# A change to a kernel

A Trainium2 kernel in raw Bass. Each change is traced through the code before it is run; then its result is given, and at the end why.

## The inputs

From the reference program:

~~~python
D_MODEL = 1024
BATCH = 1
SEQ = 256
DEPTH = 1
MIX_WIDTH = D_MODEL
HEAD_DIM = 64
A_WIDTH = D_MODEL // 4
B_WIDTH = D_MODEL // 2
C_WIDTH = D_MODEL // 4
A_HEADS = A_WIDTH // HEAD_DIM
B_HEADS = B_WIDTH // HEAD_DIM
C_GROUPS = C_WIDTH // HEAD_DIM
IN_COLS = 2 * A_WIDTH + 3 * B_WIDTH + 2 * C_WIDTH
CHUNK = 128
MOBA_BLOCK = 256
MOBA_TOPK = 3
Q_BLK = 64
CONV_WIDTH = 31
MEM_LEN = 256
X_HEADS = 4
X_HEAD_DIM = D_MODEL // X_HEADS
D_FF = 4 * D_MODEL
EPS = 1e-6
DEPTH_2 = 2
N_MIXERS = 3
GRID_W = 64
Q_BLOCK = 128
D_FF_2 = 2816
FFN_RES = 0.5
DIFF_HEAD_DIM = 64
DIFF_HEADS = D_MODEL // (2 * DIFF_HEAD_DIM)
ROPE_THETA = 500000.0
ROPE_DIMS = DIFF_HEAD_DIM // 4
NA_HEAD_DIM = 64
NA_HEADS = D_MODEL // NA_HEAD_DIM
NA_WIN_H = 8
NA_WIN_W = 16
GQA_HEAD_DIM = 64
GQA_Q_HEADS = D_MODEL // GQA_HEAD_DIM
GQA_KV_HEADS = GQA_Q_HEADS // 4
AXIAL_THETA = 10000.0
N_A = len(range(0, DEPTH_2, N_MIXERS))
N_B = len(range(1, DEPTH_2, N_MIXERS))
_drawn_inputs = setup_inputs
def setup_inputs(seed=0):
    out = dict(first_inputs(seed))
    for name, value in second_inputs(seed + 1).items():
        if name != "x":
            out[name + "_2"] = value
    return out
def setup_inputs(seed=0):
    import zlib
    import numpy as np
    out = dict(_drawn_inputs(seed))
    spreads = {}
    factors = {'gate_ln_g': 10.465,
     'gate_ln_b': 21.841,
     'b_s': 16.519,
     'conv_gn_b': 12.221,
     'na_rpb_2': 5.675,
     'b_dw': 3.172,
     'conv_gn_g': 2.922,
     'diff_lambda_2': 2.835}
    for name, (base, spread) in spreads.items():
        noise = np.random.default_rng([zlib.crc32(name.encode()), seed]).standard_normal(out[name].shape)
        drawn = base * np.exp(spread * noise) if base else spread * noise
        out[name] = __import__('jax').numpy.asarray(drawn.astype(out[name].dtype))
    for name, factor in factors.items():
        out[name] = (out[name] * factor).astype(out[name].dtype)
    return out
~~~

## The kernel

This version passes the check below. Parts that the changes do not touch are left out, as marked.

~~~python
from contextlib import ExitStack
import numpy as np
import concourse.bass as bass
from concourse import mybir
F32 = mybir.dt.float32
F32R = mybir.dt.float32r
ACT = mybir.ActivationFunctionType
ALU = mybir.AluOpType
AX_X = mybir.AxisListType.X
P = 128
D = 1024
S = 256
KT = D // P
TT = S // P
EPS = 1e-6
NSLOT = 3
CH = 2048
FF1, FF2 = 4096, 2816
RELU_BLOCKS = FF1 // 256
GLU_BLOCKS = FF2 // 256
FAR = 1e30
C_MIX = 0
C_CROSS = C_MIX + 22
C_RELU = C_CROSS + 8
C_LAYER = C_RELU + 2 * RELU_BLOCKS
PER_LAYER = 2 * 3 * GLU_BLOCKS + 16
N_CHUNKS = C_LAYER + 2 * PER_LAYER
def c_layer(layer):
    c = C_LAYER + layer * PER_LAYER
    return c, c + 3 * GLU_BLOCKS, c + 3 * GLU_BLOCKS + 16
ATT = {
    "moba": dict(units=8, u0=0, e0=0, per_out=2, scale=0.125, parts=1, per_chunk=4, steps=10),
    "cross": dict(units=4, u0=8, e0=4, per_out=1, scale=1.0 / 16, parts=1, per_chunk=1, steps=6),
    "diff": dict(units=8, u0=12, e0=8, per_out=1, scale=0.125, parts=2, per_chunk=2, steps=11),
# ... lines 35 to 42 stand in the diff
    "near": "q0 k0 v0 q1 0 k1 1 v1 2 q2 3 k2 4 v2 5 6 q3 7 k3 8 v3 9 10 11 o0 12 o1 13 14 o2 15 16 17 o3",
}
STAGES = {"moba": (C_MIX, 0), "cross": (C_CROSS, 18), "diff": (c_layer(0)[1], 22), "near": (c_layer(1)[1], 34)}
def plan(kind):
    c, n = STAGES[kind]
    for word in PLAN[kind].split():
        if len(word) == 2 and word[0].isalpha():
            yield word[0], int(word[1]), c, n
            c += 1
            n += word[0] != "o"
        elif word.isdigit():
            yield "step", int(word), None, None
# ... lines 55 to 60 stand in the diff
    heads = []
    if s < a["units"]:
        heads += [(letter, s // a["per_chunk"]) for letter in "qk"]
# ... lines 64 to 69 stand in the diff
    q = np.arange(P)
    dist = np.zeros((P, TT, S), np.float32)
    for tt in range(TT):
        d = (tt * P + q)[:, None] - t[None, :]
        dist[:, tt] = np.where(d >= 0, d, FAR)
    ident = np.eye(P, dtype=np.float32)
# ... lines 76 to 82 left out
    for base in (0, 64):
# ... lines 84 to 92 left out
    window = np.tile(np.where(inside, 0.0, -FAR).astype(np.float32), (2, 1))
    return np.concatenate([ident, group, mean, rot, cos, sin, window, dist.reshape(P, -1)], axis=1)
TABLE_COLS = 4 * P + 2 * S + 64
def build(nc, w, table, out):
    with ExitStack() as ctx:
# ... lines 98 to 105 left out
        t1 = sb("t1", [P, TT, D])
        hT = (sb("hT_hi", [P, KT, S], F32R), sb("hT_lo", [P, KT, S], F32R))
        yT = (sb("yT_hi", [P, KT, S], F32R), sb("yT_lo", [P, KT, S], F32R))
# ... lines 109 to 112 left out
        big = sb("big", [P, 3 * CH])
# ... lines 114 to 119 left out
        bias = big[:, :].rearrange("p (h j c) -> p h j c", h=16, j=6)
        conv_in = qT[:, 4:7, :].rearrange("p a b -> p (a b)")[:, 0:2 * 286].rearrange("p (i t) -> p i t", i=2)
        b_mix = kT[:, 4:6, :]
        ln_g = kT[:, 6, :]
        ln_b = kT[:, 7, :]
        wsT = vv[:, 0, 512:1024].rearrange("p (h t) -> p h t", h=4)
        dist = vv[:, 1, 512:1024]
# ... lines 127 to 131 left out
        ws_raw = att_bias[:, 0, :].rearrange("p (h t) -> p h t", h=4)
        tab = sb("tab", [P, TABLE_COLS])
        ident = tab[:, 0:P]
# ... lines 135 to 139 left out
        window = tab[:, 4 * P + 2 * S:TABLE_COLS]
        par_rows = sb("par_rows", [68, P])
        par = sb("par", [P, 68])
        lam_rows = sb("lam_rows", [P, 4, 64])
        sub_gain = sb("sub_gain", [P, P])
# ... lines 145 to 153 left out
        hraw = t1[:, 0, 0:512]
        gate = t1[:, 0, 512:1024]
        rope_t = sb("rope_t", [P, 512])
        sub_dump = att_bias
        sub_out = sb("sub_out", [P, 2, S])
# ... lines 159 to 165 stand in the diff
        gains_in = [sem("gain_post_in"), sem("gain_pre_in")]
        x_in, mem_in, tab_in, small_in = sem("x_in"), sem("mem_in"), sem("tab_in"), sem("small_in")
        bias_in, out_done = sem("bias_in"), sem("out_done")
        masked, const_set = sem("ws_masked"), sem("const_set")
        par_T, par_ready = sem("par_transposed"), sem("par_ready")
        y_half, sq_post, r_post, t1_post, x_new = (sem(n) for n in ("y_half", "sq_post", "r_post", "t1_post", "x_new"))
        sq_pre, r_pre, normed, turned, h_hi, h_lo = (sem(n) for n in ("sq_pre", "r_pre", "normed", "turned", "h_hi", "h_lo"))
        b_evac = sem("b_evac")
        gate_done, hraw_done, hid_hi, hid_lo = (sem(n) for n in ("gate_done", "hraw_done", "hid_hi_done", "hid_lo_done"))
        s_ready, m_ready, e_ready, p_ready, t_ready, pt_ready, o_ready, o_hi, o_lo = (
# ... lines 176 to 179 left out
        v_centered, v_sq, v_r, v_normed, mix_ready, ya_raw, glu_ready, conv_done = (
            sem(n) for n in ("v_centered", "v_sq", "v_r", "v_normed", "mix_ready", "ya_raw", "glu_ready", "conv_done"))
        cm_ready, c_centered, c_sq, c_var, c_root, c_norm, c_silu, yc_hi, yc_lo, ya_hi, ya_lo = (
            sem(n) for n in ("conv_mean", "conv_centered", "conv_sq", "conv_var", "conv_root", "conv_norm",
                             "conv_silu", "yc_hi", "yc_lo", "ya_hi", "ya_lo"))
        lam_dot, lam_exp, lam_ready, bias_masked = sem("lam_dot"), sem("lam_exp"), sem("lam_ready"), sem("bias_masked")
# ... lines 186 to 193 left out
        def row_bcast(ap, n):
            return bass.AP(ap.tensor, ap.offset, [[0, P], [1, n]])
# ... lines 196 to 199 left out
        def b_bank(n):
            return ps[:, n % 2, :]
        def score_bank(kind, u, part):
            return ps[:, 4 + (part if kind == "diff" else u % 2), :]
        PT_BANK, OUT_BANK = 6, 7
        NORM_LAST = [C_CROSS - 1, C_RELU - 1, C_LAYER - 1]
        for layer in range(2):
            f1, c_att, f2 = c_layer(layer)
            NORM_LAST += [c_att - 1, f2 - 1, f2 + 3 * GLU_BLOCKS - 1]
        N_NORMS = len(NORM_LAST)
# ... lines 210 to 214 left out
        def wcols(m, c0, n, k0=0, kn=KT):
# ... lines 216 to 218 left out
        def _(sp):
            def load(c, src, dims=KT):
                slot = c % NSLOT if isinstance(c, int) else None
# ... lines 222 to 224 left out
            def load_in_loop(c0, i, per, j, src, dims=KT):
                slot = (c0 + j) % NSLOT
                sp.wait_ge(lo_done, i * per + (c0 + j - NSLOT + 1))
                sp.dma_start(raw[:, slot, :].rearrange("p (k n) -> p k n", k=dims), src).then_inc(landed[slot], 16)
            def load_pre_gain(n):
                if n:
                    sp.wait_ge(normed, TT * n)
                sp.dma_start(gain[:, 1, :], row_bcast(pre_gains[n], D)).then_inc(gains_in[1], 16)
            def load_gains(j):
                if j:
                    sp.wait_ge(t1_post, TT * j)
                sp.dma_start(gain[:, 0, :], row_bcast(post_gains[j], D)).then_inc(gains_in[0], 16)
                if j < N_NORMS - 1:
                    load_pre_gain(2 + j)
            def load_stage(kind, sources, norm):
# ... lines 240 to 266 stand in the diff
                                    o=(w["w_out"][0], 0)), 0)
            load_stage("cross", dict(q=(w["w_xq"][0], 0), o=(w["w_xo"][0], 0)), 1)
            up, down = w["w_ff1"][0], w["w_ff2"][0]
            load(C_RELU, wcols(up, 0, 256))
            with sp.Fori(0, (RELU_BLOCKS - 1) // 3) as i:
# ... lines 272 to 278 left out
            def gated(c0, which, layer, j):
                wg, wu, wd = (w[f"{which}_{n}_2"][layer] for n in ("wg", "wu", "wd"))
                load(c0, wcols(wg, 0, 256))
                load(c0 + 1, wcols(wu, 0, 256))
                with sp.Fori(0, GLU_BLOCKS - 1) as i:
                    load_in_loop(c0 + 2, i, 3, 0, wg[:, bass.ds(i * 256 + 256, 256)].rearrange("(k p) n -> p k n", p=P))
                    load_in_loop(c0 + 2, i, 3, 1, wu[:, bass.ds(i * 256 + 256, 256)].rearrange("(k p) n -> p k n", p=P))
                    load_in_loop(c0 + 2, i, 3, 2, wd[bass.ds(i * 256, 256), :].rearrange("(k p) n -> p k n", p=P), 2)
                load(c0 + 3 * GLU_BLOCKS - 1, wd[FF2 - 256:FF2, :].rearrange("(k p) n -> p k n", p=P), 2)
                load_gains(j)
            for layer, (kind, m_in, m_out) in enumerate((("diff", "diff_w_in_2", "diff_w_out_2"),
                                                         ("near", "na_w_in_2", "na_w_out_2"))):
                f1, c_att, f2 = c_layer(layer)
# ... lines 292 to 295 left out
            for t in range(TT):
                sp.wait_ge(x_new, TT * (N_NORMS - 1) + t + 1)
                sp.dma_start(out[0, t * P:(t + 1) * P, :], x[:, t, :]).then_inc(out_done, 16)
            sp.wait_ge(out_done, 16 * TT)
        @block.gpsimd
        def _(pool):
            link = linker(pool, pool_link)
# ... lines 303 to 333 stand in the diff
                pool.tensor_tensor(dst, dst, minus_half[:, 0:1], ALU.pow).then_inc(done, 1)
            def pre_norm(n):
# ... lines 336 to 338 left out
            def norm(j):
                for t in range(TT):
                    k = 32 + TT * j + t
                    inverse_root(rstd[:, k:k + 1], ssq[:, k:k + 1], sq_post, TT * j + t + 1, r_post)
                if j < N_NORMS - 1:
                    pre_norm(2 + j)
# ... lines 345 to 368 stand in the diff
            link = linker(act, act_link)
            def split(c):
                if c >= N_CHUNKS:
                    return
                slot = c % NSLOT
                act.wait_ge(landed[slot], 16 * (c // NSLOT + 1))
                if c >= NSLOT:
                    act.wait_ge(used, c - NSLOT + 1)
                act.copy(w_hi[:, slot, :], raw[:, slot, :]).then_inc(hi_done, 1)
            def split_in_loop(c, i, per):
                if isinstance(i, int):
                    return split(c + i * per)
                slot = c % NSLOT
                act.wait_ge(landed[slot], i * (16 * per // NSLOT) + 16 * (c // NSLOT + 1))
                act.wait_ge(used, i * per + (c - NSLOT + 1))
                act.copy(w_hi[:, slot, :], raw[:, slot, :]).then_inc(hi_done, 1)
            def squares(n, src, src_ready):
# ... lines 386 to 393 stand in the diff
                                   accum_out=ssq[:, k:k + 1]).then_inc(sq_pre, 1)
            def turned_hi(n, dst, bank=4):
                for b in range(4):
                    t, k0 = b // 2, 4 * (b % 2)
                    act.wait_ge(turned, 4 * n + b + 1)
                    act.copy(dst[0][:, k0:k0 + 4, t * P:(t + 1) * P],
                             ps[:, bank + b, :].rearrange("p (k s) -> p k s", k=4)).then_inc(h_hi, 1)
            def norm(j):
                for t in range(TT):
                    if t == 0:
                        act.wait_ge(y_half, j + 1)
                    else:
                        act.wait_ge(used, NORM_LAST[j] + 1)
                    k = 32 + TT * j + t
                    act.activation(t1[:, t, :], ps[:, 2 * t:2 * t + 2, :].rearrange("p a b -> p (a b)"), ACT.Square,
                                   scale=1.0 / 32, accum_out=ssq[:, k:k + 1]).then_inc(sq_post, 1)
# ... lines 410 to 415 stand in the diff
                if kind == "diff" and s >= 3:
                    u = s - 3
                    act.wait_ge(sub_turned, u + 1)
                    act.copy(yT[0][:, u, :], ps[:, OUT_BANK, 256:512]).then_inc(o_hi, 1)
                if s < n_units:
                    b = s % 2
                    act.wait_ge(m_ready, u0 + s + 1)
                    if s >= 2:
                        act.wait_ge(p_ready, u0 + s - 1)
                    for j in range(2 * parts):
                        if kind in ("moba", "near"):
                            src = att_bias[:, b, 256 * j:256 * j + 256]
                        else:
                            src = score_bank(kind, s, j // 2)[:, 256 * (j % 2):256 * (j % 2) + 256]
                        ins = act.activation(expd[:, b, 256 * j:256 * j + 256], src, ACT.Exp,
                                             bias=neg_top[:, b, j:j + 1], scale=1.0 if kind == "near" else a["scale"],
# ... lines 432 to 448 left out
                if kind == "diff" and 0 <= s - 2 < n_units:
                    u = s - 2
                    act.wait_ge(o_ready, u0 + u + 1)
                    if u >= 2:
                        act.wait_ge(sub_on, u - 1)
                    for t in range(TT):
                        if u or t:
                            act.wait_ge(sub_sq_done, TT * u + t)
                        act.activation(sub_dump[:, 0, 0:P], ps[:, OUT_BANK, t * P:(t + 1) * P], ACT.Square,
# ... lines 458 to 463 stand in the diff
                if name == "conv_out":
                    act.wait_ge(c_var, 1)
                    act.wait_ge(const_set, 2)
                    act.activation(glu_a, ps[:, 3, :], ACT.Sqrt, bias=eps_col[:, 0:1]).then_inc(c_root, 1)
                    act.wait_ge(c_norm, 1)
                    for i in range(2):
                        act.activation(glu_a[:, 256 * i:256 * i + 256], sig[:, 256 * i:256 * i + 256], ACT.Silu,
                                       scale=par[:, 64 + i:65 + i], bias=par[:, 66 + i:67 + i]).then_inc(c_silu, 1)
# ... lines 472 to 484 left out
            def product_out(kind, name, digit, n):
                bank = b_bank(n)
# ... lines 487 to 496 left out
                elif name in "vV":
                    dst = vv if name == "v" else vm
                    ins = act.copy(dst[:, :, 256 * digit:256 * digit + 256], bank.rearrange("p (t d) -> p t d", t=TT))
                else:
                    dst = {"q": qT, "k": kT, "K": kmT}[name]
                    ins = act.copy(dst[:, tiles, :], bank.rearrange("p (a s) -> p a s", a=2))
                ins.then_inc(b_evac, 1)
            def stage(kind):
                late = None
                for (name, digit, c, n), step_next in items(kind):
                    if name == "step":
                        attention_step(kind, digit)
                        if late is not None:
                            split(late)
                        late = None
                    elif c is None:
                        other_step(name)
                    else:
                        if name != "o":
                            act.wait_ge(used, c + 1)
# ... lines 517 to 530 stand in the diff
            norm(1)
            act.wait_ge(used, C_RELU + 1)
            act.activation(gate, ps[:, 4, :], ACT.Relu).then_inc(gate_done, 1)
            split(C_RELU + NSLOT)
            act.wait_ge(hraw_done, 1)
            act.copy(hid[0][:, :, :], hraw.rearrange("p (a s) -> p a s", a=2)).then_inc(hid_hi, 1)
            with act.Fori(0, (RELU_BLOCKS - 1) // 3) as i:
                for j in range(3):
                    c0 = C_RELU + 1
                    act.wait_ge(used, i * 6 + (c0 + 2 * j + 1))
                    act.wait_ge(hraw_done, i * 3 + (j + 1))
                    act.activation(gate, ps[:, 4, :], ACT.Relu).then_inc(gate_done, 1)
                    split_in_loop(c0 + NSLOT + 2 * j, i, 6)
                    act.wait_ge(used, i * 6 + (c0 + 2 * j + 2))
# ... lines 545 to 551 stand in the diff
                act.wait_ge(used, c0 + 1)
                act.activation(gate, ps[:, 4, :], ACT.Silu).then_inc(gate_done, 1)
                split(c0 + NSLOT)
                split(c0 + 1 + NSLOT)
                act.wait_ge(hraw_done, b0 + 1)
                act.copy(hid[0][:, :, :], hraw.rearrange("p (a s) -> p a s", a=2)).then_inc(hid_hi, 1)
                def step(i):
                    c = c0 + 2
                    act.wait_ge(used, i * 3 + (c + 1))
# ... lines 561 to 564 left out
                    act.wait_ge(used, i * 3 + (c + 3))
                    act.wait_ge(hraw_done, i + (b0 + 2))
                    act.copy(hid[0][:, :, :], hraw.rearrange("p (a s) -> p a s", a=2)).then_inc(hid_hi, 1)
                    split_in_loop(c + NSLOT + 2, i, 3)
# ... lines 569 to 575 stand in the diff
                norm(3 + 3 * layer)
                stage(kind)
                norm(4 + 3 * layer)
                gated(f2, 2 * layer + 1)
                norm(5 + 3 * layer)
        @block.vector
        def _(dve):
            link = linker(dve, dve_link)
            def split(c):
                if c >= N_CHUNKS:
                    return
                slot = c % NSLOT
                dve.wait_ge(hi_done, c + 1)
                dve.tensor_tensor(w_lo[:, slot, :], raw[:, slot, :], w_hi[:, slot, :],
                                  ALU.subtract).then_inc(lo_done, 1)
            def split_in_loop(c, i, per):
                if isinstance(i, int):
                    return split(c + i * per)
                slot = c % NSLOT
# ... lines 595 to 605 left out
            def turned_lo(n, dst, bank=4):
                for b in range(4):
                    t, k0 = b // 2, 4 * (b % 2)
                    dve.wait_ge(h_hi, 4 * n + b + 1)
                    part = (slice(None), slice(k0, k0 + 4), slice(t * P, (t + 1) * P))
                    dve.tensor_tensor(dst[1][part], ps[:, bank + b, :].rearrange("p (k s) -> p k s", k=4),
                                      dst[0][part], ALU.subtract).then_inc(h_lo, 1)
            def norm(j):
                for t in range(TT):
                    k = 32 + TT * j + t
                    dve.wait_ge(r_post, TT * j + t + 1)
                    if t == 0:
                        dve.wait_ge(gains_in[0], 16 * (j + 1))
                    dve.scalar_tensor_tensor(t1[:, t, :], ps[:, 2 * t:2 * t + 2, :].rearrange("p a b -> p (a b)"),
                                             rstd[:, k:k + 1], gain[:, 0, :], ALU.mult, ALU.mult).then_inc(t1_post, 1)
                    dve.wait_ge(t1_post, TT * j + t + 1)
                    dve.scalar_tensor_tensor(x[:, t, :], t1[:, t, :], half.get(j, 1.0), x[:, t, :],
                                             ALU.mult, ALU.add).then_inc(x_new, 1)
# ... lines 624 to 641 stand in the diff
                        acc = sig[:, 256 * i:256 * i + 256]
                        tap = par[:, 2 * k + i:2 * k + i + 1]
                        if k == 0:
                            dve.tensor_scalar(acc, conv_in[:, i, 0:S], tap, par[:, 62 + i:63 + i],
                                              ALU.mult, ALU.add).then_inc(conv_done, 1)
                        else:
                            dve.wait_ge(conv_done, 2 * (k - 1) + i + 1)
# ... lines 649 to 663 stand in the diff
                if name == "conv_out":
                    dve.wait_ge(c_root, 1)
                    link(dve.reciprocal(glu_a, glu_a))
                    dve.tensor_tensor(sig, sig, glu_a, ALU.mult).then_inc(c_norm, 1)
                    dve.wait_ge(yc_hi, 1)
# ... lines 669 to 675 stand in the diff
                                          ALU.subtract).then_inc(v_centered, 1)
                if name == "gate_scale":
                    for t in range(TT):
                        dve.wait_ge(v_r, t + 1)
                        link(dve.scalar_tensor_tensor(va[:, t, :], va[:, t, :], ln_s[:, 6 + t:7 + t], ln_g,
                                                      ALU.mult, ALU.mult))
                        dve.tensor_tensor(va[:, t, :], va[:, t, :], ln_b, ALU.add).then_inc(v_normed, 1)
# ... lines 683 to 700 left out
            def attention_step(kind, s, done_before, chunk_next):
# ... lines 702 to 761 left out
                def out_lo(u):
# ... lines 763 to 771 left out
                    else:
                        tile = (2 if kind == "moba" else 0) + e
                        tiles, src = slice(tile, tile + 1), bank[:, 0:256].rearrange("p (a s) -> p a s", a=1)
# ... lines 775 to 787 left out
            def stage(kind):
                late, done_before = None, False
                for (name, digit, c, n), step_next in items(kind):
                    if name == "step":
                        attention_step(kind, digit, done_before, not step_next)
                        done_before = not step_next
                        if late is not None:
                            split(late)
                        late = None
                    elif c is None:
# ... lines 798 to 804 stand in the diff
                dve.tensor_tensor(hid[1][:, :, :], hraw.rearrange("p (a s) -> p a s", a=2), hid[0][:, :, :],
                                  ALU.subtract).then_inc(hid_lo, 1)
            def rope(j):
                order = [d for name, d, _, _ in plan("diff") if name == "rot"].index(j)
                dst = (qT, kT)[j // 4][:, 2 * (j % 4):2 * (j % 4) + 2, :]
# ... lines 810 to 827 left out
            with dve.Fori(0, (RELU_BLOCKS - 1) // 3) as i:
                for j in range(3):
                    c = C_RELU + 1 + 2 * j
                    dve.wait_ge(gate_done, i * 3 + (j + 2))
                    dve.wait_ge(hid_lo, i * 3 + (j + 1))
                    dve.scalar_tensor_tensor(hraw, ps[:, 4, :], 0.0, gate,
                                             ALU.max, ALU.mult).then_inc(hraw_done, 1)
# ... lines 835 to 841 stand in the diff
                split(c0 + NSLOT)
                dve.wait_ge(gate_done, g0 + 1)
                dve.wait_ge(used, c0 + 2)
                dve.tensor_tensor(hraw, gate, ps[:, 5, :], ALU.mult).then_inc(hraw_done, 1)
                split(c0 + 1 + NSLOT)
                hidden_lo(b0 + 1)
                def step(i):
                    c = c0 + 2
                    split_in_loop(c + NSLOT, i, 3)
                    dve.wait_ge(gate_done, i + (g0 + 2))
                    dve.wait_ge(used, i * 3 + (c + 2))
                    dve.wait_ge(hid_lo, i + (b0 + 1))
                    dve.tensor_tensor(hraw, gate, ps[:, 5, :], ALU.mult).then_inc(hraw_done, 1)
                    split_in_loop(c + NSLOT + 1, i, 3)
                    hidden_lo(i + (b0 + 2))
                    split_in_loop(c + NSLOT + 2, i, 3)
# ... lines 858 to 864 stand in the diff
                norm(3 + 3 * layer)
                stage(kind)
                norm(4 + 3 * layer)
                gated(f2, 2 * layer + 1)
# ... lines 869 to 879 stand in the diff
                        ins = pe.matmul(o, lo, src[0][:, k, :], start=False, stop=(k == KT - 1))
                return ins
            def rows_product(src, tiles, slot, width, banks, first, last, half_sem=None):
                wh, wl = (m[:, slot, :].rearrange("p (k n) -> p k n", k=len(tiles)) for m in (w_hi, w_lo))
# ... lines 884 to 895 left out
            def turn(n, src=t1, bank=4):
                for t in range(TT):
                    pe.wait_ge(normed, TT * n + t + 1)
                    for b in range(2):
                        for k in range(4):
                            col = P * (4 * b + k)
                            ins = pe.transpose(ps[:, bank + 2 * t + b, k * P:(k + 1) * P], src[:, t, col:col + P],
                                               ident)
                        ins.then_inc(turned, 1)
            def attention_step(kind, s):
# ... lines 906 to 973 left out
                    turn_prob(s - 1)
# ... lines 975 to 980 stand in the diff
                if name == "conv_var":
                    pe.wait_ge(c_sq, 1)
                    pe.matmul(ps[:, 3, :], group_mean, glu_a, start=True, stop=True).then_inc(c_var, 1)
                if name == "mix":
# ... lines 985 to 992 left out
                if name == "rot":
                    order = [d for n, d, _, _ in plan("diff") if n == "rot"].index(digit)
                    chunk_n = [n for name, d, _, n in plan("diff") if name == "qk"[digit // 4] and d == digit % 4][0]
                    pe.wait_ge(b_evac, chunk_n + 1)
                    if order >= 2:
                        pe.wait_ge(rope_mul, order - 1)
                    for n in range(2):
# ... lines 1000 to 1006 stand in the diff
                    if name == "step":
                        pe.wait_ge(b_evac, products_of(kind, digit))
                        attention_step(kind, digit)
# ... lines 1010 to 1018 left out
                    if n >= 2:
                        pe.wait_ge(b_evac, n - 1)
                    src = yT if name in "KV" else hT
                    if name in "wvV":
# ... lines 1023 to 1029 stand in the diff
                if outs == 0:
                    pe.wait_ge(b_evac, n_last + 1)
                    if kind == "moba":
# ... lines 1033 to 1039 left out
                elif kind == "moba":
                    pe.wait_ge(o_lo, 2 * digit)
                elif kind == "cross":
                    pe.wait_ge(o_lo, ATT[kind]["e0"] + digit + 1)
                else:
                    pe.wait_ge(o_lo, ATT[kind]["e0"] + 2 * digit + 2)
                banks = [[ps[:, 2 * t + nb, :] for nb in range(2)] for t in range(TT)]
# ... lines 1047 to 1090 stand in the diff
                    pe.wait_ge(gate_done, i + (g0 + 1))
                    up(c, i, 3, 4)
# ... lines 1093 to 1099 stand in the diff
                    step(i, False)
# ... lines 1101 to 1116 stand in the diff
    from concourse.bass_utils import run_bass_kernel_spmd
    nc = bacc.Bacc("TRN2", target_bir_lowering=False, num_devices=1)
# ... lines 1119 to 1126 left out
    table = nc.dram_tensor("shape_tables", arrays["shape_tables"].shape, F32, kind="ExternalInput").ap()
# ... lines 1128 to 1131 left out
~~~

## The check

Each version is built for the chip and then run in the instruction-level simulator with its race detector on. The run must end, and the outputs must be finite and agree with the reference within bounds. A version can fail by a data race, a semaphore race, a deadlock, NaN or inf, wrong values, a read of memory that it has not written, or a refusal by the build. The simulator fills memory that was never written with NaN and refuses most reads of bytes that still belong to an earlier tile.

## Change 1, to the kernel above

~~~diff
--- before.py
+++ after.py
@@ -35,8 +35,9 @@
     "near": dict(units=16, u0=20, e0=16, per_out=2, scale=0.125, parts=1, per_chunk=4, steps=18),
 }
 PLAN = {
-    "moba": ("g0 a0 K0 glu K1 taps0 K2 taps1 K3 taps2 V0 taps3 V1 conv_mean V2 conv_var V3 conv_out "
-             "u0 w0 gate_norm q0 gate_scale k0 v0 mix q1 0 k1 1 v1 mix_out 2 3 o0 4 o3 5 6 o1 7 8 9 o2"),
+    "moba": ("g0 a0 mem glu consts u0 w0 gate_norm K0 taps0 K1 gate_scale taps1 K2 mix taps2 K3 mix_out taps3 "
+             "V0 taps4 V1 taps5 V2 taps6 V3 taps7 q0 conv_mean k0 conv_var v0 conv_out "
+             "0 q1 1 k1 2 v1 3 o0 4 o3 5 o1 6 7 8 9 o2"),
     "cross": "q0 q1 0 q2 1 q3 2 3 o0 4 o1 5 o2 o3",
     "diff": ("q0 k0 rot0 v0 rot4 lambda q1 0 k1 rot1 1 v1 rot5 q2 2 k2 rot2 3 v2 rot6 q3 4 k3 rot3 5 v3 rot7 "
              "6 o0 7 o1 8 o2 9 10 o3"),
@@ -55,6 +56,8 @@
         else:
             name = word.rstrip("0123456789")
             yield name, int(word[len(name):] or 0), None, None
+def product_number(kind, letter, digit):
+    return [n for name, d, _, n in plan(kind) if (name, d) == (letter, digit)][0]
 def products_of(kind, s):
     a = ATT[kind]
     number = {(name, digit): n for name, digit, _, n in plan(kind)}
@@ -64,6 +67,7 @@
     if s >= 2:
         heads.append(("v", (s - 2) // a["per_chunk"]))
     return 1 + max(number.get(head, 0) for head in heads)
+N_SMALL = 14
 LAM_INIT = 0.8 - 0.6 * float(np.exp(-0.3 * 0))
 def shape_tables():
     t = np.arange(S)
@@ -159,7 +163,7 @@
         gated_u = sub_out[:, :, :].rearrange("p a s -> p (a s)")
         sub_stat = sb("sub_stat", [P, 2, 4])
         eps_col = sb("eps_col", [P, 1])
-        mem_rows = big[:, 2 * CH:3 * CH].rearrange("p (t d) -> p t d", t=TT)
+        mem_rows = big[:, CH:2 * CH].rearrange("p (t d) -> p t d", t=TT)
         ps = ctx.enter_context(nc.psum_tensor("ps", [P, 8, 512], F32))
         landed = [sem(f"chunk_landed_{s}") for s in range(NSLOT)]
         hi_done, lo_done, used = sem("hi_done"), sem("lo_done"), sem("chunk_used")
@@ -240,27 +244,39 @@
                 for name, digit, c, _ in plan(kind):
                     if c is None:
                         continue
+                    if c == 2:
+                        load_small()
                     m, at = sources[name]
                     if name == "o":
                         load(c, m[256 * digit:256 * digit + 256, :].rearrange("(k p) n -> p k n", p=P), 2)
                     else:
                         load(c, wcols(m, at + 256 * digit, 256))
-                    if name == "q" and kind == "diff":
-                        load_bias(32 * digit, 32)
-                    if kind == "moba" and c == 2:
-                        load_pre_gain(1)
                 load_gains(norm)
-            def load_bias(p0, n):
-                sp.wait_ge(o_lo, ATT["diff"]["e0"])
-                rpb = w["na_rpb_2"]
-                for p in range(p0, p0 + n):
-                    r, c = p // 64, p % 64
-                    sp.dma_start(bias[p:p + 1], bass.AP(rpb.tensor, (5 - r) * 31 + 15 - c, [[465, 16], [31, 6], [1, 64]])
-                                 ).then_inc(bias_in, 16)
+            def load_small():
+                load_pre_gain(1)
+                sp.dma_start(mem_rows, w["mem"][0].rearrange("(t p) d -> p t d", p=P)).then_inc(mem_in, 16)
+                small = [
+                    (ws_raw, w["w_s"][0].rearrange("h t s -> t h s")),
+                    (par_rows[0:62, :], w["w_dw"][0].rearrange("k (i p) -> (k i) p", p=P)),
+                    (par_rows[62:64, :], w["b_dw"][0].rearrange("(i p) -> i p", p=P)),
+                    (par_rows[64:66, :], w["conv_gn_g"][0].rearrange("(i p) -> i p", p=P)),
+                    (par_rows[66:68, :], w["conv_gn_b"][0].rearrange("(i p) -> i p", p=P)),
+                    (sub_gain[:, :], row_bcast(w["diff_subln_2"][0], P)),
+                    (ln_g, row_bcast(w["gate_ln_g"][0], 256)),
+                    (ln_b, row_bcast(w["gate_ln_b"][0], 256)),
+                    (lam_rows[:, :, :].rearrange("p a b -> p (a b)"), row_bcast(w["diff_lambda_2"][0, 0], 256)),
+                    (dist, table[:, TABLE_COLS:TABLE_COLS + 512])]
+                bs = w["b_s"][0]
+                for odd in range(2):
+                    for c in range(TT):
+                        small.append((b_mix[64 * odd:64 * odd + 64, :, c * P:(c + 1) * P],
+                                      bass.AP(bs.tensor, bs.offset + odd * P, [[0, 64], [2 * P, 2], [1, P]])))
+                assert len(small) == N_SMALL
+                for dst, src in small:
+                    sp.dma_start(dst, src).then_inc(small_in, 16)
             sp.dma_start(x[:, :, :], w["x"][0].rearrange("(t p) d -> p t d", p=P)).then_inc(x_in, 16)
             load_pre_gain(0)
             sp.dma_start(tab[:, :], table[:, 0:TABLE_COLS]).then_inc(tab_in, 16)
-            sp.dma_start(mem_rows, w["mem"][0].rearrange("(t p) d -> p t d", p=P)).then_inc(mem_in, 16)
             w_in, w_xkv = w["w_in"][0], w["w_xkv"][0]
             load_stage("moba", dict(g=(w_in, 2304), a=(w_in, 2048), u=(w_in, 0), w=(w_in, 256), q=(w_in, 512),
                                     k=(w_in, 1024), v=(w_in, 1536), K=(w_xkv, 0), V=(w_xkv, D),
@@ -303,31 +319,13 @@
             pool.memset(minus_half[:, :], -0.5).then_inc(const_set, 1)
             pool.memset(eps_col[:, :], EPS).then_inc(const_set, 1)
             pool.memset(conv_in[:, :, 0:30], 0.0).then_inc(const_set, 1)
-            n = 0
-            for dst, src in (
-                (ws_raw, w["w_s"][0].rearrange("h t s -> t h s")),
-                (par_rows[0:62, :], w["w_dw"][0].rearrange("k (i p) -> (k i) p", p=P)),
-                (par_rows[62:64, :], w["b_dw"][0].rearrange("(i p) -> i p", p=P)),
-                (par_rows[64:66, :], w["conv_gn_g"][0].rearrange("(i p) -> i p", p=P)),
-                (par_rows[66:68, :], w["conv_gn_b"][0].rearrange("(i p) -> i p", p=P)),
-                (sub_gain[:, :], row_bcast(w["diff_subln_2"][0], P)),
-                (ln_g, row_bcast(w["gate_ln_g"][0], 256)),
-                (ln_b, row_bcast(w["gate_ln_b"][0], 256)),
-                (lam_rows[:, :, :].rearrange("p a b -> p (a b)"), row_bcast(w["diff_lambda_2"][0, 0], 256)),
-                (dist, table[:, TABLE_COLS:TABLE_COLS + 512]),
-            ):
-                pool.dma_start(dst, src).then_inc(small_in, 16)
-                n += 1
-            bs = w["b_s"][0]
-            for h in range(4):
-                for c in range(TT):
-                    pool.dma_start(b_mix[64 * (h % 2):64 * (h % 2) + 64, h // 2, c * P:(c + 1) * P],
-                                   bass.AP(bs.tensor, bs.offset + h * P, [[0, 64], [1, P]])).then_inc(small_in, 16)
-                    n += 1
-            assert n == 18
-            pool.wait_ge(small_in, 16 * 18)
-            pool.affine_select(out=ws_raw, in_=ws_raw, compare_op=ALU.is_ge, fill=0.0, base=0,
-                               pattern=[[0, 4], [-1, P]], channel_multiplier=1).then_inc(masked, 1)
+            def load_bias(p0, n):
+                pool.wait_ge(o_lo, ATT["diff"]["e0"])
+                rpb = w["na_rpb_2"]
+                for p in range(p0, p0 + n):
+                    r, c = p // 64, p % 64
+                    pool.dma_start(bias[p:p + 1], bass.AP(rpb.tensor, (5 - r) * 31 + 15 - c, [[465, 16], [31, 6], [1, 64]])
+                                 ).then_inc(bias_in, 16)
             def inverse_root(dst, src, ready, count, done):
                 pool.wait_ge(ready, count)
                 link(pool.tensor_scalar(dst, src, EPS, None, ALU.add))
@@ -345,24 +343,28 @@
             pool.wait_ge(const_set, 1)
             pre_norm(0)
             pre_norm(1)
+            pool.wait_ge(small_in, 16 * N_SMALL)
+            pool.affine_select(out=ws_raw, in_=ws_raw, compare_op=ALU.is_ge, fill=0.0, base=0,
+                               pattern=[[0, 4], [-1, P]], channel_multiplier=1).then_inc(masked, 1)
             for t in range(TT):
                 inverse_root(ln_s[:, 6 + t:7 + t], ln_s[:, 4 + t:5 + t], v_sq, t + 1, v_r)
             norm(0)
             norm(1)
+            load_bias(0, 64)
             norm(2)
+            load_bias(64, 64)
+            pool.wait_ge(bias_in, 16 * P)
+            for h in range(16):
+                pool.tensor_tensor(bias[:, h], bias[:, h],
+                                   window.rearrange("p (j c) -> p j c", j=1).broadcast_to([P, 6, 64]),
+                                   ALU.add).then_inc(bias_masked, 1)
             norm(3)
             for u in range(8):
                 pool.wait_ge(sub_sq_done, TT * (u + 1))
                 link(pool.tensor_scalar(sub_stat[:, u % 2, 2:4], sub_stat[:, u % 2, 0:2], EPS, None, ALU.add))
                 pool.tensor_tensor(sub_stat[:, u % 2, 2:4], sub_stat[:, u % 2, 2:4], minus_half[:, :],
                                    ALU.pow).then_inc(sub_r, 1)
-            norm(4)
-            pool.wait_ge(bias_in, 16 * P)
-            for h in range(16):
-                pool.tensor_tensor(bias[:, h], bias[:, h],
-                                   window.rearrange("p (j c) -> p j c", j=1).broadcast_to([P, 6, 64]),
-                                   ALU.add).then_inc(bias_masked, 1)
-            for j in range(5, N_NORMS):
+            for j in range(4, N_NORMS):
                 norm(j)
         @block.scalar
         def _(act):
@@ -386,8 +388,10 @@
                 for t in range(TT):
                     src_ready(t)
                     k = TT * n + t
-                    if n < 2:
-                        dump = big[:, n * CH + t * D:n * CH + (t + 1) * D]
+                    if n == 0:
+                        dump = t1[:, t, :]
+                    elif n == 1:
+                        dump = big[:, t * D:(t + 1) * D]
                     else:
                         dump = ps[:, 2 * t:2 * t + 2, :].rearrange("p a b -> p (a b)")
                     act.activation(dump, src[:, t, :], ACT.Square, scale=1.0 / 32,
@@ -410,6 +414,7 @@
                 if j < N_NORMS - 1:
                     squares(2 + j, x, lambda t: act.wait_ge(x_new, TT * j + t + 1))
                     turned_hi(2 + j, hT)
+                    split(NORM_LAST[j] + NSLOT)
             def attention_step(kind, s):
                 a = ATT[kind]
                 n_units, u0, per, parts = a["units"], a["u0"], a["per_out"], a["parts"]
@@ -458,6 +463,8 @@
                                        scale=P ** -0.5, accum_out=sub_stat[:, u % 2, t:t + 1]
                                        ).then_inc(sub_sq_done, 1)
             def other_step(name):
+                if name == "mem":
+                    turned_hi(1, yT)
                 if name == "conv_var":
                     act.wait_ge(c_centered, 1)
                     act.activation(glu_a, sig, ACT.Square).then_inc(c_sq, 1)
@@ -517,14 +524,14 @@
                             product_out(kind, name, digit, n)
                         if step_next:
                             late = c + NSLOT
-                        else:
+                        elif c not in NORM_LAST:
                             split(c + NSLOT)
-            for c in range(NSLOT):
-                split(c)
             squares(0, x, lambda t: act.wait_ge(x_in, 16))
+            turned_hi(0, hT)
+            split(0)
+            split(1)
             squares(1, mem_rows, lambda t: act.wait_ge(mem_in, 16))
-            turned_hi(0, hT)
-            turned_hi(1, yT, 0)
+            split(2)
             stage("moba")
             norm(0)
             stage("cross")
@@ -545,7 +552,6 @@
                     act.wait_ge(hraw_done, i * 3 + (j + 2))
                     act.copy(hid[0][:, :, :], hraw.rearrange("p (a s) -> p a s", a=2)).then_inc(hid_hi, 1)
                     split_in_loop(c0 + NSLOT + 2 * j + 1, i, 6)
-            split(C_LAYER - 1 + NSLOT)
             norm(2)
             def gated(c0, f):
                 b0 = RELU_BLOCKS + GLU_BLOCKS * f
@@ -569,7 +575,6 @@
                 with act.Fori(0, GLU_BLOCKS - 2) as i:
                     step(i)
                 step(GLU_BLOCKS - 2)
-                split(c0 + 3 * GLU_BLOCKS - 1 + NSLOT)
             for layer, kind in enumerate(("diff", "near")):
                 f1, c_att, f2 = c_layer(layer)
                 gated(f1, 2 * layer)
@@ -624,18 +629,13 @@
                 if j < N_NORMS - 1:
                     scale_rows(2 + j, x, t1)
                     turned_lo(2 + j, hT)
-            for c in range(NSLOT):
-                split(c)
-            dve.wait_ge(par_T, 1)
-            dve.tensor_copy(par[:, :], ps[:, 7, 0:68]).then_inc(par_ready, 1)
-            dve.wait_ge(par_T, 2)
-            dve.tensor_copy(wsT, ps[:, 6, :].rearrange("p (h t) -> p h t", h=4)).then_inc(par_ready, 1)
-            dve.wait_ge(small_in, 16 * 18)
-            dve.tensor_scalar(sub_gain[:, :], sub_gain[:, :], 1.0 - LAM_INIT, None, ALU.mult)
+                    split(NORM_LAST[j] + NSLOT)
             scale_rows(0, x, t1)
+            turned_lo(0, hT)
+            split(0)
+            split(1)
             scale_rows(1, mem_rows, mem_rows)
-            turned_lo(0, hT)
-            turned_lo(1, yT, 0)
+            split(2)
             def conv_taps(k0, k1):
                 for k in range(k0, k1):
                     for i in range(2):
@@ -649,15 +649,24 @@
                             dve.scalar_tensor_tensor(acc, conv_in[:, i, k:k + S], tap, acc,
                                                      ALU.mult, ALU.add).then_inc(conv_done, 1)
             def other_step(name, digit):
+                if name == "mem":
+                    turned_lo(1, yT)
+                if name == "consts":
+                    dve.wait_ge(par_T, 1)
+                    dve.tensor_copy(par[:, :], ps[:, 2, 0:68]).then_inc(par_ready, 1)
+                    dve.wait_ge(par_T, 2)
+                    dve.tensor_copy(wsT, ps[:, 3, :].rearrange("p (h t) -> p h t", h=4)).then_inc(par_ready, 1)
+                    dve.wait_ge(small_in, 16 * N_SMALL)
+                    dve.tensor_scalar(sub_gain[:, :], sub_gain[:, :], 1.0 - LAM_INIT, None, ALU.mult)
+                    dve.wait_ge(par_ready, 2)
                 if name == "glu":
                     dve.wait_ge(b_evac, 2)
                     dve.wait_ge(const_set, 3)
                     dve.tensor_tensor(conv_in[:, :, 30:30 + S], glu_a.rearrange("p (i s) -> p i s", i=2),
                                       sig.rearrange("p (i s) -> p i s", i=2), ALU.mult).then_inc(glu_ready, 1)
                     dve.wait_ge(glu_ready, 1)
-                    dve.wait_ge(par_ready, 2)
                 if name == "taps":
-                    conv_taps(8 * digit, min(8 * digit + 8, 31))
+                    conv_taps(4 * digit, min(4 * digit + 4, 31))
                 if name == "conv_mean":
                     dve.wait_ge(cm_ready, 1)
                     dve.tensor_tensor(sig, sig, ps[:, 2, :], ALU.subtract).then_inc(c_centered, 1)
@@ -669,7 +678,7 @@
                     dve.tensor_tensor(yT[1][:, 6:8, :], glu_a.rearrange("p (a s) -> p a s", a=2), yT[0][:, 6:8, :],
                                       ALU.subtract).then_inc(yc_lo, 1)
                 if name == "gate_norm":
-                    dve.wait_ge(b_evac, 12)
+                    dve.wait_ge(b_evac, product_number("moba", "w", 0) + 1)
                     link(dve.tensor_scalar(ln_s[:, 2:4], ln_s[:, 0:2], 1.0 / 256, None, ALU.mult))
                     for t in range(TT):
                         dve.tensor_scalar(va[:, t, :], va[:, t, :], ln_s[:, 2 + t:3 + t], None,
@@ -798,7 +807,7 @@
                         other_step(name, digit)
                     elif step_next:
                         late = c + NSLOT
-                    else:
+                    elif c not in NORM_LAST:
                         split(c + NSLOT)
             def hidden_lo(n):
                 dve.wait_ge(hid_hi, n)
@@ -835,7 +844,6 @@
                     split_in_loop(c + NSLOT, i, 6)
                     hidden_lo(i * 3 + (j + 2))
                     split_in_loop(c + 1 + NSLOT, i, 6)
-            split(C_LAYER - 1 + NSLOT)
             norm(2)
             def gated(c0, f):
                 b0 = g0 = RELU_BLOCKS + GLU_BLOCKS * f
@@ -858,7 +866,6 @@
                 with dve.Fori(0, GLU_BLOCKS - 2) as i:
                     step(i)
                 step(GLU_BLOCKS - 2)
-                split(c0 + 3 * GLU_BLOCKS - 1 + NSLOT)
             for layer, kind in enumerate(("diff", "near")):
                 f1, c_att, f2 = c_layer(layer)
                 gated(f1, 2 * layer)
@@ -869,11 +876,13 @@
                 norm(5 + 3 * layer)
         @block.tensor
         def _(pe):
-            def transposed_product(src, slot, bank):
+            def transposed_product(src, slot, bank, norm=None):
                 wh, wl = (m[:, slot, :].rearrange("p (k n) -> p k n", k=KT) for m in (w_hi, w_lo))
                 for n in range(2):
                     o = bank[:, 256 * n:256 * n + 256]
                     for k in range(KT):
+                        if norm is not None and n == 0 and k % 4 == 0:
+                            pe.wait_ge(h_lo, 4 * norm + 3 + k // 4)
                         hi, lo = wh[:, k, 128 * n:128 * n + 128], wl[:, k, 128 * n:128 * n + 128]
                         pe.matmul(o, hi, src[0][:, k, :], start=(k == 0), stop=False)
                         pe.matmul(o, hi, src[1][:, k, :], start=False, stop=False)
@@ -975,6 +984,15 @@
                 if 0 <= s - 2 < n_units:
                     weigh_values(s - 2)
             def other_step(kind, name, digit, n_done):
+                if name == "mem":
+                    turn(1, mem_rows)
+                if name == "consts":
+                    pe.wait_ge(small_in, 16 * N_SMALL)
+                    pe.transpose(ps[:, 2, 0:68], par_rows[:, :], ident[0:68, 0:68]).then_inc(par_T, 1)
+                    pe.wait_ge(masked, 1)
+                    for h in range(4):
+                        ins = pe.transpose(ps[:, 3, h * P:(h + 1) * P], ws_raw[:, h, :], ident)
+                    ins.then_inc(par_T, 1)
                 if name == "conv_mean":
                     pe.wait_ge(conv_done, 62)
                     pe.matmul(ps[:, 2, :], group_mean, sig, start=True, stop=True).then_inc(cm_ready, 1)
@@ -1000,7 +1018,7 @@
                         ins = pe.matmul(ps[:, 2 + order % 2, 256 * n:256 * n + 256], rot,
                                         (qT, kT)[digit // 4][:, 2 * (digit % 4) + n, :], start=True, stop=True)
                     ins.then_inc(rot_ready, 1)
-            def stage(kind):
+            def stage(kind, norm=None):
                 outs = 0
                 n_last = 0
                 for name, digit, c, n in plan(kind):
@@ -1023,7 +1041,8 @@
                         ins = rows_product(src, range(KT), c % NSLOT, 256,
                                            [[b_bank(n)[:, 256 * t:256 * t + 256]] for t in range(TT)], True, True)
                     else:
-                        ins = transposed_product(src, c % NSLOT, b_bank(n))
+                        after = norm if c == STAGES[kind][0] else 1 if (name, digit) == ("K", 0) else None
+                        ins = transposed_product(src, c % NSLOT, b_bank(n), after)
                     ins.then_inc(used, 1)
                     n_last = n
             def out_product(kind, digit, c, outs, n_last):
@@ -1047,44 +1066,33 @@
                 rows_product(yT, range(2 * digit, 2 * digit + 2), c % NSLOT, 512, banks, outs == 0, outs == 3,
                              y_half if outs == 3 else None).then_inc(used, 1)
             pe.wait_ge(tab_in, 16)
-            pe.wait_ge(masked, 1)
-            pe.transpose(ps[:, 7, 0:68], par_rows[:, :], ident[0:68, 0:68]).then_inc(par_T, 1)
-            for h in range(4):
-                ins = pe.transpose(ps[:, 6, h * P:(h + 1) * P], ws_raw[:, h, :], ident)
-            ins.then_inc(par_T, 1)
-            pe.wait_ge(par_ready, 2)
             turn(0)
-            turn(1, mem_rows, 0)
-            pe.wait_ge(h_lo, 8)
-            stage("moba")
+            stage("moba", 0)
             turn(2)
-            pe.wait_ge(h_lo, 12)
-            stage("cross")
+            stage("cross", 2)
             turn(3)
-            pe.wait_ge(h_lo, 16)
             def down(c, i, per, blocks, first, last):
                 pe.wait_ge(lo_done, i * per + (c + 1))
                 pe.wait_ge(hid_lo, blocks)
                 banks = [[ps[:, 2 * t + nb, :] for nb in range(2)] for t in range(TT)]
                 rows_product(hid, range(2), c % NSLOT, 512, banks, first, last,
                              y_half if last else None).then_inc(used, 1)
-            def up(c, i, per, bank):
+            def up(c, i, per, bank, norm=None):
                 pe.wait_ge(lo_done, i * per + (c + 1))
-                transposed_product(hT, c % NSLOT, ps[:, bank, :]).then_inc(used, 1)
+                transposed_product(hT, c % NSLOT, ps[:, bank, :], norm).then_inc(used, 1)
             def relu_steps(i, opens):
                 for j in range(3):
                     c = C_RELU + 1 + 2 * j
                     pe.wait_ge(hraw_done, i * 3 + (j + 1))
                     up(c, i, 6, 4)
                     down(c + 1, i, 6, i * 3 + (j + 1), opens and j == 0, False)
-            up(C_RELU, 0, 0, 4)
+            up(C_RELU, 0, 0, 4, 3)
             relu_steps(0, True)
             with pe.Fori(1, (RELU_BLOCKS - 1) // 3) as i:
                 relu_steps(i, False)
             down(C_LAYER - 1, 0, 0, RELU_BLOCKS, False, True)
             turn(4)
-            pe.wait_ge(h_lo, 20)
-            def gated(c0, f):
+            def gated(c0, f, norm):
                 b0 = g0 = RELU_BLOCKS + GLU_BLOCKS * f
                 def step(i, opens):
                     c = c0 + 2
@@ -1093,7 +1101,7 @@
                     pe.wait_ge(hraw_done, i + (b0 + 1))
                     up(c + 1, i, 3, 5)
                     down(c + 2, i, 3, i + (b0 + 1), opens, False)
-                up(c0, 0, 0, 4)
+                up(c0, 0, 0, 4, norm)
                 up(c0 + 1, 0, 0, 5)
                 step(0, True)
                 with pe.Fori(1, GLU_BLOCKS - 1) as i:
@@ -1101,16 +1109,13 @@
                 down(c0 + 3 * GLU_BLOCKS - 1, 0, 0, b0 + GLU_BLOCKS, False, True)
             for layer, kind in enumerate(("diff", "near")):
                 f1, c_att, f2 = c_layer(layer)
-                gated(f1, 2 * layer)
+                gated(f1, 2 * layer, 4 + 3 * layer)
                 turn(5 + 3 * layer)
-                pe.wait_ge(h_lo, 4 * (6 + 3 * layer))
-                stage(kind)
+                stage(kind, 5 + 3 * layer)
                 turn(6 + 3 * layer)
-                pe.wait_ge(h_lo, 4 * (7 + 3 * layer))
-                gated(f2, 2 * layer + 1)
+                gated(f2, 2 * layer + 1, 6 + 3 * layer)
                 if layer == 0:
                     turn(7)
-                    pe.wait_ge(h_lo, 32)
 _UNUSED = ("gqa_w_in_2", "gqa_w_out_2", "gqa_qk_norm_2")
 def kernel(**inputs):
     import concourse.bacc as bacc
~~~

### Trace

1. Hunks in order.
- PLAN moba is reordered: `mem` and `consts` are added, u0/w0 and the gate steps move up, taps come in fours, and `mix_out` now stands between K3 and V0.
- `product_number` and `N_SMALL = 14` are added.
- `mem_rows` moves to big[:, 2048:4096].
- SP: `load_small` runs before chunk 2 and carries mem and the small DMAs. The SP bias loads are gone.
- Pool: the small DMAs go, the mask moves after `pre_norm(1)`, and bias loads and masking come before norm(3).
- ACT/DVE: the norm-0 dump is t1, the norm-1 dump is big[:, 0:2048], splits of NORM_LAST+3 move into `norm`, and `turned_*(1, yT)` moves into step `mem`.
- DVE: `consts` copies from banks 2 and 3, and the gate_norm wait is by name.
- PE: h_lo waits move into the first product, K0 waits on norm 1, and `consts` transposes into banks 2 and 3.

2. SP count: ten fixed entries plus 2*2 b_mix entries is 14 = N_SMALL, so 224 is the total awaited by PE, DVE and Pool. In b_mix, head h = 2*i + odd sits at offset odd*128 + i*256. The source is [64,2,128], the destination `b_mix[64*odd:..., :, c*P:...]` is [64,2,128], and this gives the old mapping.

3. Can startup block? Chunks 0 and 1 need no wait. Before chunk 2, SP waits normed >= 2. That comes from `scale_rows(0)`, fed by `squares(0)` and `pre_norm(0)`, and none of these needs chunk 2. Then mem_in and small_in follow. ACT does `turned_hi(0)`, split 0, split 1, squares(1), split 2; DVE mirrors it. Pool `pre_norm(1)` needs sq_pre 4, then small_in 224, then `masked`. PE `consts` waits on both, after g0 and a0. No cycle appears in the printed lines.

4. h_lo thresholds. `turned_lo` block b is (t = b//2, k group b%2). For norm 0, `4*norm + 3 + k//4` gives 3 at k=0 (blocks 0, 1, 2, so k 0..3 of both t) and 4 at k=4. K0 gives 7 and 8. Cross, norm 2, gives 11 and 12; the last, norm 9, gives 39 and 40. The wait occurs for n == 0 only, and PE is in order, so n = 1 is covered.

5. Does the earlier start hit PSUM still in use? At h_lo 11, block 2 is of t = 1, so normed for t = 1 has fired. Both squares dumps into banks 0..3 are therefore over. A gated `up` writes bank 4, whose block 0 has h_lo done. Bank 7 may still be read, but nothing writes it then. Closed by the order turned, h_hi, h_lo.

6. turn(1) now uses banks 4..7 as turn(0) did. PE reaches `mem` after g0, which waited h_lo 4, so the readers are done. `consts` writes banks 2 and 3, which b_bank (0, 1) never uses. conv_mean waits conv_done 62, and DVE issues taps after `dve.wait_ge(par_ready, 2)`, which orders bank 2's reuse.

7. par, wsT and small data: PE lost its own par_ready wait. The mix wait is in lines left out; a v_normed wait would cover it, because DVE passes par_ready 2 before gate_scale. ln_g and ln_b are read by DVE after its small_in wait.

8. Norm dumps: t1[:, t] is written by ACT, then sq_pre, Pool, r_pre, DVE scale. Ordered. big[:, 0:2048] is away from mem_rows at 2048:4096. The views of big at lines 114 to 119 are left out, so g0/a0 destinations cannot be placed.

9. Bias on the Pool queue: `pool.wait_ge(o_lo, 8)` covers the moba and cross outputs. There are 64 + 64 DMAs, and bias_in 2048 is waited before masking. The SWDGE full count means landed data. The wait for o_lo 8, the last cross output, and the bias DMAs need nothing that Pool does later, so there is no cycle.

10. Deferred splits: moba's o2 is chunk 21 = NORM_LAST[0]; the stage skips it and norm(0) does split(24) on ACT and DVE. C_RELU-1 and the gated ends are likewise done once. The counts of hi_done and lo_done stay in chunk order.

11. Who reads yT while the plan runs? PE has `src = yT if name in "KV" else hT`, and both products cover all eight k tiles (`range(KT)` for V). So normalized memory must stay in yT until V3. In the old plan V3 came before conv_out, u0, w0, mix and mix_out. The new order is K2, mix, taps2, K3, mix_out, taps3, V0 ... V3.

12. What does mix_out write? Its body is in lines left out. The printed evidence is that `out_product` reads yT tiles `range(2*digit, 2*digit+2)`; moba attention outputs go to tile `2 + e`, that is 2..5; and conv_out writes yT[..][:, 6:8]. Tiles 0 and 1 can only be the gated branch, with semaphores ya_raw, ya_hi and ya_lo. No non-numeric step follows mix_out except the conv steps, whose DVE lines concern yc.

13. Trace at that point. Products are g0=0, a0=1, u0=2, w0=3, K0..K3=4..7, V0=8. ACT evacuates K3 and goes to mix_out, writing hi tiles 0 and 1; DVE follows with lo. PE for V0 waits on its chunk and on `b_evac, n - 1` = 7, meaning K2's evacuation, and reads yT[0][:, 0:2]. V1..V3 read the same tiles again. No printed wait ties those reads to ya_hi, or the writes to V3's `used`. If the write wins, V holds gated-branch data.

14. Is conv_out safe? It comes after V3, q0, k0 and v0, and its ACT work follows V3's evacuation, so yT[6:8] is free. That guards the conv branch but not tiles 0 and 1. A hidden wait in mix_out for V3 could change this from a race to a stall; none is printed.

15. Weighing: startup, h_lo, PSUM and bias all close. The remaining fault is the gated branch written into yT tiles 0 and 1 before V0..V3 have read them. It is inferred from the reader and the tile split, since the writing line is left out. The detector should meet the unordered ACT write against the PE read before final values are compared. The forecast is a data race, with wrong values behind it.

Verdict before the run: it fails with a data race (chance of passing: 36 in 100).

### Result

The version failed with a data race.

~~~text
RaceCondition: Single-core race (core 0)
WRITE(yT_hi) without proper synchronization with prior op READ(yT_hi) which is PE instruction #479, but this WRITE is only synchronized with PE instructions through #429.
Prior Instruction I-3869 :  PE Matmult out=[dt.float32@ps_set+512:[[4096, 128], [1, 256]]] in=[dt.float32r@w_lo_set:[[6144, 128], [1, 256]], dt.float32r@yT_hi_set:[[2048, 128], [1, 128]]] start_tensor_calc=False stop_tensor_calc=False tile_size=(128, 128) tile_position=(0, 0) 
Current Instruction I-872 : ACT TensorCopy wait:S[ya_raw]>=1 out=[dt.float32r@yT_hi_set:[[2048, 128], [1, 512]]] in=[dt.float32@sub_out_set:[[512, 128], [1, 512]]]  update:S[ya_hi]++1
~~~

## Trying a fix

Step 13 found it. The WRITE is ACT's `mix_out` copy, `ya_raw` to `ya_hi`. The READ, PE #479, has a 256-wide `w_lo` operand and starts bank 1 at 512: V1, product 9. Moving `mix_out` behind V3 supplies ACT's wait for V3's `used`.

~~~diff
--- before.py
+++ after.py
@@ -36,6 +36,6 @@
 }
 PLAN = {
-    "moba": ("g0 a0 mem glu consts u0 w0 gate_norm K0 taps0 K1 gate_scale taps1 K2 mix taps2 K3 mix_out taps3 "
-             "V0 taps4 V1 taps5 V2 taps6 V3 taps7 q0 conv_mean k0 conv_var v0 conv_out "
+    "moba": ("g0 a0 mem glu consts u0 w0 gate_norm K0 taps0 K1 gate_scale taps1 K2 mix taps2 K3 taps3 "
+             "V0 taps4 V1 taps5 V2 taps6 V3 mix_out taps7 q0 conv_mean k0 conv_var v0 conv_out "
              "0 q1 1 k1 2 v1 3 o0 4 o3 5 o1 6 7 8 9 o2"),
     "cross": "q0 q1 0 q2 1 q3 2 3 o0 4 o1 5 o2 o3",
~~~

ACT evacuates V3 before it reaches `mix_out`, so the reads of yT by all the K and V products are over. Chunk and product numbers stay. On DVE `mix_out` still precedes taps7, so PE's wait for `conv_done` 62 keeps its place before bank 2 is reused. The left-out body of `mix_out` may depend on its position, and the late bias loads or deferred splits may hide a second fault; the first risk looks small. Chance of passing: 77 in 100.

The patched version passed the check.

The pass confirms that the new place of `mix_out` removes the race. The patched version was not run on a chip. The patch cures the fault. It gives up the overlap of the gated copy with V0 to V3, but the rest of the reordering stays. The forecast's DVE order rests on the left-out body of `mix_out`. Another place is behind `conv_out`, with `mix` moved too, as before the change; that order was not run with the rest of change 1.

## Why change 1 failed

The deciding rule is write-after-read order between engines, and the message supplies it: a tile may be overwritten only when its last read on the other engine is ordered before the write, by a wait of the writer or through a chain of waits. Before the change, `mix_out` stood well behind V3 in the plan, so ACT had already passed `act.wait_ge(used, c + 1)` for every memory product when it reached the copy.

A chip could be harmed too: the Trainium skill's page "Trainium Architecture — The Big Picture" says engines run independently and unsynced concurrent access to the same memory is a real hazard. Not run.

The trace in hindsight. The forecast was right. Steps 11 to 13 decided it. Step 12 is false in "No non-numeric step follows mix_out except the conv steps": `taps3` to `taps7`, five steps, follow too. They do not write yT in the printed code, so the conclusion stands. Step 12 inferred the writer from left-out lines, and the message confirms it for yT_hi. Step 14's open doubt about a hidden wait in `mix_out` is settled: the ACT write carried only the ya_raw wait, and it was synchronised with PE only through #429, so not with #479, the read in V1. Step 7 guessed at the mix wait and step 8 left the g0/a0 destinations open; the patched version's pass raises no objection to either.

To carry over. When a static plan is reordered so that a step writing part of a shared operand buffer moves earlier, list every later product that still reads the whole buffer, and find the wait, or the chain of waits, that orders the last of them before the write.
